# A change to a kernel

A Trainium2 kernel in raw Bass. Each change is traced through the code before it is run; then its result is given, and at the end why.

## The inputs

From the reference program:

~~~python
D_MODEL = 1024
BATCH = 1
SEQ = 1024
DEPTH = 2
RG_WIDTH = D_MODEL // 2
RG_BLOCKS = 8
RG_BLOCK = RG_WIDTH // RG_BLOCKS
CONV_WIDTH = 4
RG_C = 8.0
GLA_HEADS = 4
GLA_VDIM = D_MODEL // 2
GLA_KDIM = GLA_VDIM // 2
GLA_HK = GLA_KDIM // GLA_HEADS
GLA_HV = GLA_VDIM // GLA_HEADS
GLA_LOWRANK = 16
GLA_GATE_TAU = 16.0
GLA_CHUNK = 64
EVEN_IN = 2 * RG_WIDTH + 2 * GLA_KDIM + 2 * GLA_VDIM + GLA_LOWRANK
MIX_WIDTH = RG_WIDTH + GLA_VDIM
FOX_HEADS = 16
FOX_HD = D_MODEL // FOX_HEADS
FOX_BLOCK = 128
ODD_IN = 4 * D_MODEL + FOX_HEADS
D_FF = 4 * D_MODEL
N_EVEN = (DEPTH + 1) // 2
N_ODD = DEPTH // 2
ALPHA = (2 * DEPTH) ** 0.25
BETA = (8 * DEPTH) ** -0.25
LN_EPS = 1e-5
RMS_EPS = 1e-6
DEPTH_2 = 1
D_MIX = D_MODEL
D_A = D_MIX // 2
D_B = D_MIX - D_A
HEADS_A = 4
HEAD_DIM_A = D_A // HEADS_A
HEADS_B = 8
CHUNK = 128
CONV_B_WIDTH = 31
D_FF_2 = 2816
CONV_F_WIDTH = 3
D_IN = 2 * D_A + 2 * D_B
DEEPNORM_ALPHA = (2.0 * DEPTH_2) ** 0.25
_first_inputs = second_inputs
def setup_inputs(seed=0):
    out = dict(first_inputs(seed))
    for name, value in second_inputs(seed + 1).items():
        if name != "x":
            out[name + "_2"] = value
    return out
def setup_inputs(seed=0):
    import zlib
    import numpy as np
    out = dict(_drawn_inputs(seed))
    spreads = {}
    factors = {'ev_conv_b': 2.803,
     'ev_rg_ba': 44.453,
     'ev_rg_bx': 31.743,
     'ev_gla_w_up': 2.748,
     'ev_gla_b_up': 8.0,
     'ev_gla_norm_g': 6.141,
     'od_b_f': 32.28,
     'od_q_norm_g': 8.0,
     'od_k_norm_g': 8.0,
     'mlp_b1': 3.722,
     'mlp_b2': 2.675,
     'ln1_g_2': 2.69}
    for name, (base, spread) in spreads.items():
        noise = np.random.default_rng([zlib.crc32(name.encode()), seed]).standard_normal(out[name].shape)
        drawn = base * np.exp(spread * noise) if base else spread * noise
        out[name] = __import__('jax').numpy.asarray(drawn.astype(out[name].dtype))
    for name, factor in factors.items():
        out[name] = (out[name] * factor).astype(out[name].dtype)
    return out
~~~

## The kernel

This version passes the check below. Parts that the changes do not touch are left out, as marked.

~~~python
from contextlib import ExitStack, contextmanager
import numpy as np
import concourse.bass as bass
from concourse import mybir
F32 = mybir.dt.float32
F32R = mybir.dt.float32r
ALU = mybir.AluOpType
ACT = mybir.ActivationFunctionType
P = 128
D = 1024
SEQ = 1024
HALF = 512
NK = D // P
NT = SEQ // P
# ... lines 15 to 22 left out
GLA_CHUNK = 64
# ... lines 24 to 27 left out
class Tally:
# ... lines 29 to 36 left out
    def wait_at(self, k):
# ... lines 38 to 41 left out
        elif self.per == 0:
# ... lines 43 to 84 left out
class Plan:
    def __init__(self):
        self.phases, self.order = {}, []
        self.items = self.tiles = 0
        self.slot_need = {}
        self.after = {}
        self.raw_last = {}
    def add(self, name, count, tiles, items, lead=0):
# ... lines 93 to 96 left out
        if items == 0:
            ph["first"] = []
            for j, (_, last, slot, _) in enumerate(tiles):
# ... lines 100 to 102 left out
                elif slot == 0:
# ... lines 104 to 106 left out
                last_by_slot[slot] = last
            self.tiles += T
            self.phases[name] = ph
            self.order.append(ph)
# ... lines 111 to 120 left out
        for j, (_, last, slot, _) in enumerate(tiles):
# ... lines 122 to 129 left out
            last_by_slot[slot] = last
# ... lines 131 to 139 left out
        for slot, last in last_by_slot.items():
            self.slot_need[slot] = self.items + (count - 1) * items + last + 1
        self.items += count * items
        for j in range(T):
            self.raw_last[j % NRAW] = self.tiles + (count - 1) * T + j
        self.tiles += count * T
        self.phases[name] = ph
        self.order.append(ph)
    def claim(self, slots):
        for s in slots:
            self.slot_need[s + 1] = self.items
NSLOT, NRAW = 9, 2
RES_DVE = {1: 4, 2: 2, 3: 4, 4: 0}
RESID_STEPS = (1, 3)
SHARED_NORMS = (1, 3, 5)
XH, XA = {}, {}
for _n in range(1, 6):
    for _t in range(8):
        _to = XA if _n in SHARED_NORMS and _t in (2, 3) else XH
        _to[_n, _t] = len(_to) + 1
FL_SLOT = 9
END_POOL = 3
FF_PLAIN = 2
FF_ROUNDS = D_FF2 // P - FF_PLAIN
FF_DOWN = D_FF2 // P // 2
FF_SLOT = {"p1": (0, 0), "p2": (0, 1), "p6": (1, 0), "p5": (3, 0), "p7": (2, 0), "p3": (2, 1), "p4": (3, 1)}
# ... lines 166 to 171 stand in the diff
def res_pool(n):
    return NT + NT * n - res_dve(n)
def transposition_order():
    norm = lambda n: ([("u", n, 0, k) for k in range(NK)] + [("x", n, i) for i in range(4)] +
                      [("u", n, 1, k) for k in range(NK)])
    gate = lambda g: [("g", g, i) for i in range(2)]
    out = [("u", 0, h, k) for h in range(2) for k in range(NK)] + gate(0) + gate(1)
    out += norm(1) + norm(2) + gate(2) + gate(3) + norm(3) + norm(4)
    out += [("w", 0), ("s", 0)] + [(s, h, i) for h in range(2) for s in "cd" for i in range(4)]
    out += [("u", 5, h, k) for h in range(2) for k in range(NK)]
    return out
BY_BLOCK = [[(4 * h + t, m) for t in range(4) for m in range(2)] for h in range(2)]
BY_COLUMN = [[(4 * h + t, m) for m in range(2) for t in range(4)] for h in range(2)]
OUT_UNITS = BY_BLOCK[0] + BY_BLOCK[1]
def odd_step(p, i):
    n = p + 1
    if p == 7:
        units = [("o", 6, (8 + 2 * i + j) % 16) for j in range(2)]
    elif i >= 5:
        units = [] if p == 6 else [("o", p, j) for j in (8 + 2 * (i - 5), 9 + 2 * (i - 5))]
    elif p == 0:
        units = []
    else:
        units = [("o", p - 1, j) for j in ((14, 15) if i == 0 else (2 * i - 2, 2 * i - 1))]
# ... lines 196 to 213 left out
for _i, _key in enumerate(OD_LAST):
    OD_BANK.append((0, 1, 5, 6, 7)[_i % 5] if _i < 10 else (0, 1, 5)[_i % 3])
    OD_USES.append(_key)
OD_AT = {key: i for i, key in enumerate(OD_USES)}
# ... lines 218 to 226 left out
def qk_at(name, n, h):
    order = [("k", 0), ("q", 0), ("q", 1), ("k", 1)] if n == 0 else [("q", 1), ("k", 1), ("k", 0), ("q", 0)]
    return 4 * n + order.index((name, h)) + 1
# ... lines 230 to 240 left out
SP_AT = {key: i for i, key in enumerate(SP_ITEMS)}
SP_A = {key: i for i, key in enumerate([k for k in SP_ITEMS if k[0] in "buv"])}
# ... lines 243 to 276 left out
EV_AT = {key: i for i, key in enumerate(EV_ITEMS)}
EV_A = {key: i for i, key in enumerate([k for k in EV_ITEMS if k[0] in ("x", "y", "ga", "gx", "z", "zu", "q", "k", "v", "g", "o")])}
T_AT = {key: i for i, key in enumerate(transposition_order())}
T_BANK, T_BEFORE = [], []
for _i, _key in enumerate(transposition_order()):
# ... lines 282 to 284 left out
    elif _key[:2] == ("d", 0):
        T_BANK.append(4 + _key[2] % 2)
    elif _key[:2] in (("c", 1), ("d", 1)):
# ... lines 288 to 291 left out
def build(nc, A, out):
    ctx = ExitStack()
    with ctx:
        base = 16512
        end = nc.sbuf_usable_end
        def at(name, shape, offset, dt=F32):
            size = int(np.prod(shape[1:])) * 4
            assert offset + size <= end, (name, offset + size, end)
            return nc.alloc_sbuf_tensor_at(name, shape, dt, offset=offset)
        KB = 1024
        X = at("X", [P, NT, D], base)
# ... lines 303 to 344 left out
        def S(name):
            name = PAST[name][0] if name in PAST else name
            if name not in sems:
                sems[name] = ctx.enter_context(nc.semaphore(name))
            return sems[name]
# ... lines 350 to 379 left out
        def tile_row(w, k_of):
            return lambda it, r: [(view3(r, 1), rows2(w, k_of(it), 1, 0, D))]
        def tile_t(w, k0, starts):
            w_ = 256 // len(starts)
            return lambda it, r: [(view3(r, 4)[:, :, i * w_:(i + 1) * w_],
                                   w.rearrange("(k p) m -> p k m", p=P)[:, k0:k0 + 4, bass.ds(s(it), w_)])
                                  for i, s in enumerate(starts)]
        ev_in, ev_out = A["ev_w_in"][0], A["ev_w_out"][0]
        od_in, od_out = A["od_w_in"][0], A["od_w_out"][0]
        def plan_even():
            tiles = []
            row = lambda r: (r[:, :], GROW[:, :])
            def tile(src, last, gate=None):
                tiles.append((src, EV_AT[last], len(tiles) % 3, gate))
            def column(m0, last):
                tile(tile_m(ev_in, lambda it: m0), last)
            def row_tile(k, last):
                tile(tile_row(ev_out, lambda it: k), last, row)
# ... lines 398 to 431 left out
        def plan_odd():
            def tile(name, p, src, slot, last, gate=None):
                odd_at[name, p] = len(odd_tiles)
                odd_tiles.append((src, ("od_w", OD_AT[last] + 1), slot, gate))
            def column(name, p, m0, slot, last):
                tile(name, p, tile_m(od_in, lambda it: m0), slot, last)
            column("k", 0, D, 3, ("k", 0, 1))
            column("q", 0, 0, 0, ("q", 0, 1))
            column("v", 0, 2 * D, 1, ("v", 0, 1))
            column("g", 0, 3 * D, 2, ("g", 0, 0))
            tile("fl", 0, tile_m(od_in, lambda it: 4 * D, 16), FL_SLOT, ("f", 0, 1))
            for p in range(8):
                n = p + 1
                if p < 7:
                    column("q", n, n * P, 0, ("q", n, 0))
                    column("k", n, n * P + D, 3 - p % 2, ("k", n, 0))
                if p:
                    column("g", p, p * P + 3 * D, 1, ("g", p, 0))
                tile("o", p, tile_row(od_out, lambda it, p=p: p), 3 - p % 2, ("o", p, 7 if p < 7 else 15),
                     lambda r: (r[:, :], GROW[:, :]))
                if p < 7:
                    column("v", n, n * P + 2 * D, 1, ("v", n, 1))
            plan.slot_need[FL_SLOT] = plan.slot_need[8]
            plan.add("odd", 1, odd_tiles, 0)
        def plan_spatial():
            w_in, w_out = A["w_in_2"], A["w_out_2"]
            tiles = []
            def tile(src, last):
                tiles.append((src, SP_AT[last], len(tiles) % 4))
            def rows(k0, mh, last):
                for k in (k0, k0 + 2):
                    tile(lambda it, r, k=k: [(view3(r, 2), rows2(w_out, k, 2, mh * 512, 512))], last)
# ... lines 464 to 484 left out
        GROW = at("GROW", [P, D], top + 8 * KB)
# ... lines 486 to 497 left out
        XG = {n: at(f"XG{n}", [P, D], a) for n, (a, _) in rows_at.items()}
        XB = {n: at(f"XB{n}", [P, D], b) for n, (_, b) in rows_at.items()}
        PROW = at("PROW", [P, n_ptile, P], scr[3])
        ADM = [at(f"ADM{i}", [P, HALF], scr[8] + (16 + 2 * i) * KB) for i in range(2)]
        ADMS = at("ADMS", [P, 2, HALF], top + 4 * KB)
        HH = at("HH", [P, 4, HALF], scr[8], F32R)
        HL = at("HL", [P, 4, HALF], scr[8] + 8 * KB, F32R)
        f0 = scr[4]
        US2H, US1H, US3H = (at(f"US{n}H", [P, 4, HALF], f0 + a * KB, F32R) for n, a in ((2, 0), (1, 16), (3, 32)))
        US2L, US1L, US3L = (at(f"US{n}L", [P, 4, HALF], f0 + a * KB, F32R) for n, a in ((2, 8), (1, 24), (3, 40)))
        RS2, RS1, RS3 = (at(f"RS{n}", [P, 4, HALF], f0 + a * KB) for n, a in ((2, 8), (1, 24), (3, 40)))
        RS4 = at("RS4", [P, 4, HALF], f0 + 16 * KB)
        FZ = at("FZ", [P, 4, 2 + HALF], f0 + 48 * KB)
        GG = at("GG", [P, 2, 2 + HALF + 6], f0 + 48 * KB)
        GV = at("GV", [P, 2 + SEQ], f0 + 48 * KB + 8 * (2 + HALF + 6))
        ZZ = {(0, 0): GG[:, 0, 0:2 + HALF], (0, 1): GG[:, 1, 0:2 + HALF], (1, 0): GV[:, 0:2 + HALF], (1, 1): GV[:, HALF:2 + SEQ]}
        FO = [at(f"FO{i}", [P, HALF], f0 + 48 * KB + 8288 + 2 * KB * i) for i in range(2)]
        LG = at("LG", [P, 256], f0 + 48 * KB + 8288 + 4 * KB)
        LB = at("LB", [P, 256], f0 + 48 * KB + 8288 + 5 * KB)
        FPH = {n: at(f"FPH_{n}", [P, HALF], scr[s] + 4 * KB * i, F32R) for n, (s, i) in FF_SLOT.items()}
        FPL = {n: at(f"FPL_{n}", [P, HALF], scr[s] + 4 * KB * i + 2 * KB, F32R) for n, (s, i) in FF_SLOT.items()}
        FPR = {n: at(f"FPR_{n}", [P, HALF], scr[s] + 4 * KB * i + 2 * KB) for n, (s, i) in FF_SLOT.items() if n in ("p7", "p4")}
        FT1, FT2 = (at(f"FT{i}", [P, HALF], scr[1] + (2 + 2 * i) * KB) for i in (1, 2))
        FRAW = at("FRAW", [P, 2, SEQ], scr[0])
        FSH = [at(f"FSH{i}", [P, 2, SEQ], a, F32R) for i, a in enumerate((f0 + 16 * KB, u0))]
        FSL = [at(f"FSL{i}", [P, 2, SEQ], a + 8 * KB, F32R) for i, a in enumerate((f0 + 16 * KB, u0))]
        WDH = [[at(f"WDH{i}{t}", [P, D], f0 + (32 * i + 8 * t) * KB, F32R) for t in range(2)] for i in range(2)]
        WDL = [[at(f"WDL{i}{t}", [P, D], f0 + (32 * i + 8 * t + 4) * KB, F32R) for t in range(2)] for i in range(2)]
        WASTE = at("WASTE", [P, D], f0 + 32 * KB)
        ffd = nc.dram_tensor("ffn_gated", [D_FF2, SEQ], F32, kind="Internal").ap()
        w_up, w_down = A["w_up_2"], A["w_down_2"]
        e0 = scr[3]
        XC = at("XC", [P, SEQ], e0)
        YG = [at(f"YG{i}", [P, SEQ], e0 + (8, 4)[i] * KB) for i in range(2)]
        GR = at("GR", [P, SEQ], e0 + 12 * KB)
        HS = at("HS", [P, SEQ], e0 + 12 * KB)
        GI = at("GI", [P, SEQ], e0 + 16 * KB)
        TH = at("TH", [P, SEQ], e0 + 20 * KB)
        AA = at("AA", [P, SEQ], e0 + 24 * KB)
        XR = at("XR", [P, 3 + SEQ], e0 + 28 * KB)
        MH = at("MH", [P, SEQ], e0 + 37 * KB, F32R)
        ML = at("ML", [P, SEQ], e0 + 41 * KB, F32R)
        ADR = [at(f"ADR{i}", [P, D], e0 + (33, 45, 49)[i] * KB) for i in range(3)]
        WGA = at("WGA", [P, P], e0 + 53 * KB)
        WGX = at("WGX", [P, P], e0 + 53 * KB + 512)
        ADRS = [at(f"ADRS{i}", [P, D], (e0 + 54 * KB, top)[i]) for i in range(2)]
        ADS = [[at(f"ADS{g}{i}", [P, 4, D], u0 + (32 * i + 16 * g) * KB) for i in range(2)] for g in range(2)]
        ADSS = [ADRS[1], GROW]
        B = [at(f"B{i}", [P, SEQ], e0 + 4 * KB * i) for i in range(7)]
        ATT = at("ATT", [P, 2, NT, P], e0)
        ZL = at("ZL", [16, SEQ], e0 + 28 * KB)
        CHM = at("CHM", [P, HALF], e0 + 32 * KB)
        VT = at("VT", [P, NT, 256], e0 + 34 * KB)
        STT_ = at("STT", [P, 16, P], e0 + 42 * KB)
        GMH = [at(f"GMH{i}", [P, SEQ], e0 + (16, 20)[i] * KB, F32R) for i in range(2)]
        GML = [at(f"GML{i}", [P, SEQ], e0 + (24, 54)[i] * KB, F32R) for i in range(2)]
        OO = [at(f"OO{i}", [P, HALF], a) for i, a in enumerate((e0 + 50 * KB, e0 + 52 * KB, e0 + 58 * KB, top + 6 * KB))]
# ... lines 555 to 560 left out
        W2R = [at(f"W2R{i}", [P, D], scr[3] + 4 * KB * i) for i in range(2)]
        ring_at = [scr[8], scr[8] + 8 * KB, scr[8] + 16 * KB, scr[4]]
        HCH, HCL, WCH, WCL = ([at(f"{n}{r}", [P, HALF], ring_at[r] + 2 * KB * i, F32R) for r in range(4)]
                              for i, n in enumerate(("HCH", "HCL", "WCH", "WCL")))
# ... lines 565 to 599 left out
        VR, NMR = (at(n, [P, 16], s0 + 64640 + 64 * i) for i, n in enumerate(("VR", "NMR")))
        LBR, LBN = (at(n, [P, 4], s0 + 64768 + 32 * i) for i, n in enumerate(("LBR", "LBN")))
        BSX = [at(f"BSX{i}", [P, P], a) for i, a in enumerate((names["BLK"], names["MASKA"], names["IDENTR"], s0 + 64832))]
# ... lines 603 to 613 left out
        def _(pe):
# ... lines 615 to 629 left out
            def three(out, parts, signal=None):
                for i, (wh, wl, xh, xl) in enumerate(parts):
# ... lines 632 to 639 left out
            def half(h):
                return slice(h * HALF, (h + 1) * HALF)
# ... lines 642 to 669 left out
            def out_item(b, tb, mh, parts, signal=None):
                o = PS[:, b * HALF:(b + 1) * HALF]
                x = slice((tb % 4) * P, (tb % 4 + 1) * P)
                for i, (wh, wl, xh, xl) in enumerate(parts):
# ... lines 674 to 677 left out
            def out_rows(rows, halves=(0, 1), between=None):
                for h in halves:
                    for i, (tb, mh) in enumerate(BY_BLOCK[h]):
# ... lines 681 to 685 left out
            def t_bank(key):
# ... lines 687 to 690 left out
                elif before is not None:
                    pe.wait_ge(S("t_free"), T_AT[before] + 1)
                return bank(T_BANK[i])
            def t_u(n, h, *ks):
                for k in ks:
# ... lines 696 to 700 left out
                    for t in range(4):
                        mm = pe.transpose(b[:, t * P:(t + 1) * P], X[:, 4 * h + t, k * P:(k + 1) * P], IDENT[:, :])
# ... lines 703 to 717 left out
            def ada_columns(sums, col, b=7):
                ada_sum.take()
                for i, s in enumerate(sums):
# ... lines 721 to 739 left out
            def seven_products(last_up):
# ... lines 741 to 772 left out
                with rounds(pe, ROUNDS_S - 1, (w1, 2), (a_free, 4), (d_free, 28), (wc, 7), (hc, 7)):
                    for i, (m, h) in enumerate(QUARTERS):
# ... lines 775 to 777 left out
            def mlp(l):
# ... lines 779 to 788 left out
                def down(quad, h, first, take=0):
                    banks = []
                    for q in range(2):
                        if first:
                            h_ready.take(2)
                        if take:
                            w_ready.take(take)
                        for j, (tb, mh) in enumerate(quad):
                            if q == 0:
                                banks.append(d_bank())
                            b = banks[j]
                            x = slice((tb % 4) * P, (tb % 4 + 1) * P)
                            t = tiles[4 + 2 * mh + q]
                            for k in range(2):
                                c = slice(k * HALF, (k + 1) * HALF)
                                i = 2 * q + k
                                last = i == 3
                                pe.matmul(bank(b), HH[:, i, x], t[0][:, c], start=(i == 0), stop=False)
                                pe.matmul(bank(b), HL[:, i, x], t[0][:, c], start=False, stop=False)
                                mm = pe.matmul(bank(b), HH[:, i, x], t[1][:, c], start=False, stop=last)
                            if last:
                                mm.then_inc(done, 1)
# ... lines 811 to 813 left out
                q0, q1 = BY_COLUMN[0][0:4], BY_COLUMN[0][4:8]
# ... lines 815 to 822 left out
                down(q0, 0, True, 1)
                t_u(n, 1, 4, 5)
                down(q1, 0, False, 1)
# ... lines 826 to 829 left out
                down(BY_COLUMN[1][0:4], 1, True)
                down(BY_COLUMN[1][4:8], 1, False)
                if l == 0:
                    pe.wait_ge(S("t_free"), T_AT["u", 1, 1, 7] + 1)
                    with rounds(pe, 6, (w_ready, 8), (a_free, 8), (d_free, 16), (h_ready, 8), (ada_sum, 2)) as it:
                        for h in range(2):
                            for i in range(4):
                                up(i, h)
                            for g in range(2):
                                down(BY_COLUMN[h][4 * g:4 * g + 4], h, g == 0, 1 - h)
# ... lines 840 to 844 left out
                    down(BY_BLOCK[0][0:4], 0, True)
                    down(BY_BLOCK[0][4:8], 0, False)
                    pe.wait_ge(S("mod_ready"), 5)
                else:
# ... lines 849 to 852 left out
                    down(BY_COLUMN[0][0:4], 0, True, 1)
                    down(BY_COLUMN[0][4:8], 0, False, 1)
# ... lines 855 to 862 left out
                down(BY_BLOCK[1][0:4], 1, True)
                t_u(n + 1, 0, 6, 7)
                down(BY_BLOCK[1][4:8], 1, False)
            h_ready = Tally(pe, S("h_ready"), 2)
            def even():
# ... lines 868 to 900 left out
                for c in range(4):
# ... lines 902 to 922 left out
                    elif c:
# ... lines 924 to 1035 left out
            def odd(fresh):
# ... lines 1037 to 1089 left out
                def scores(s, part):
# ... lines 1091 to 1096 left out
                    elif tb == 3 and p:
# ... lines 1098 to 1100 left out
                    for i, (a, b) in enumerate(((QH, KH), (QH, KL), (QL, KH))):
# ... lines 1102 to 1107 left out
                def turn_probs(s, h):
# ... lines 1109 to 1112 left out
                    for b in range(tb + 1):
# ... lines 1114 to 1119 left out
                        elif b == tb:
# ... lines 1121 to 1205 left out
            def spatial(fresh):
# ... lines 1207 to 1263 left out
                for c0 in (0, 2):
                    for h in range(2):
                        for c in (c0, c0 + 1):
                            for m in range(2):
# ... lines 1268 to 1273 left out
                                elif h == 0 and i == 1:
                                    t_rows(4, 2, 3)
                                    t_u(4, 1, 0, 1)
                                elif h == 0 and i == 2:
                                    t_u(4, 1, 2, 3)
                                elif h == 0 and i == 3:
# ... lines 1280 to 1325 left out
            def ffn(fresh):
# ... lines 1327 to 1340 left out
                    for k in range(4):
                        if r == 0 and name in made:
                            pe.wait_ge(*past(made[name], k + 1))
                        w = slice(k * P, (k + 1) * P)
                        pe.matmul(bank(b), wh[:, w], xh[:, k0 + k, c], start=start and k == 0, stop=False, skip_group_check=True)
                        pe.matmul(bank(b), wh[:, w], xl[:, k0 + k, c], start=False, stop=False, skip_group_check=True)
                        mm = pe.matmul(bank(b), wl[:, w], xh[:, k0 + k, c], start=False, stop=(k == 3), skip_group_check=True)
                    mm.then_inc(S("fp_mm"), 1)
                def round_(r):
                    b = r % 2
                    if r >= 2:
                        pe.wait_ge(*past("fp_c", 4 * (r - 1)))
                    product(r, "p1", b, True)
                    if r:
                        pe.wait_ge(*past("fp_d", 3 * (r - 1) + 1))
                    product(r, "p2", 6, True)
                    pe.wait_ge(*past("fp_c", 4 * r + 1))
                    product(r, "p6", b, False)
                    if r:
                        pe.wait_ge(*past("fp_d", 3 * r))
                    product(r, "p5", 7, True)
                    pe.wait_ge(*past("fp_c", 4 * r + 2))
                    product(r, "p7", b, False)
                    pe.wait_ge(*past("fp_c", 4 * r + 3))
# ... lines 1365 to 1374 stand in the diff
                        else:
                            pe.wait_ge(*past("fd_add", n - 7))
                        o = bank(FD_BANK[n % 8])
                        x = slice(tb * P, (tb + 1) * P)
                        wh, wl = WDH[s][mh], WDL[s][mh]
                        pe.wait_ge(*past("fd_w", 2 * j + 2 if h or order != BY_COLUMN[0] else 2 * j + mh + 1))
                        for k in range(2):
                            if i == 0:
                                pe.wait_ge(*past("fd_lo", 4 * j + 2 * h + k + 1))
                            c = slice(k * HALF, (k + 1) * HALF)
                            pe.matmul(o, FSH[s][:, k, x], wh[:, c], start=(k == 0), stop=False)
                            pe.matmul(o, FSL[s][:, k, x], wh[:, c], start=False, stop=False)
                            mm = pe.matmul(o, FSH[s][:, k, x], wl[:, c], start=False, stop=(k == 1))
                        mm.then_inc(S("fd_mm"), 1)
                up(0, 0, fresh)
                up(0, 1)
                t_u(5, 1, 0, 1)
                up(0, 2, None, {2: (2,), 5: (3,)})
                up(0, 3, None, {2: (4,), 5: (5,)})
                t_u(5, 1, 6, 7)
                for m in range(4):
                    up(1, m, fresh if m == 0 else None)
                assert turn["a"] % NA == 0
                a_free.wait_at(NA - 1)
                for r in range(FF_ROUNDS):
# ... lines 1400 to 1409 stand in the diff
            mlp(1)
            spatial(4)
            ffn(5)
        @block.scalar
        def _(act):
            gd = Tally(act, S("gemm_done"))
            chain = Chain(act, S("act_chain"))
            mine = Tally(act, S("a_free"), NA)
            turn = [0]
            half = lambda h: slice(h * HALF, (h + 1) * HALF)
            col = lambda t, j: t[:, j:j + 1]
            def a_bank():
                gd.take()
                turn[0] += 1
                return bank((turn[0] - 1) % NA)
            def settle():
                act.sem_inc(S("turns"), 1)
            def free(ins):
                ins.then_inc(S("a_free"), 1)
                mine.skip()
            ada_step = Tally(act, S("ada_step"), 6 * NK)
            ada_row = lambda l, j, k, n: A["ada_w"][l, j].rearrange("(k p) m -> p k m", p=P)[:, k:k + n, :]
            def block_stds(h):
                act.wait_ge(S("nv"), nv_done[0] + 1)
# ... lines 1434 to 1437 left out
            def squares(t, waste, sem, count):
                act.wait_ge(S(sem), count)
                chain.done(act.activation(waste, X[:, t, :], ACT.Square, bias=MV8[:, t, 0:1], scale=-1.0,
                                          accum_out=MV8[:, t, 1:2]))
            def root(out, squared):
                act.activation(out, squared, ACT.Sqrt, bias=EPSL[:, :], scale=1.0 / D).then_inc(S("ns"), 1)
            def share_norm(n):
                act.wait_ge(S("nmr"), SHARED_NORMS.index(n) + 1)
                for t in (2, 3):
                    act.activation(X[:, t, :], X[:, t, :], ACT.Identity, bias=NMX[:, t:t + 1],
# ... lines 1448 to 1508 left out
            def even():
# ... lines 1510 to 1514 left out
                def issue(*js):
                    for j in js:
# ... lines 1517 to 1520 left out
                        m = 2 * D if r == 0 else (r - 1) * D
                        act.dma_start(ADR[j % 3][:, :], src[:, k, m:m + D]).then_inc(S(f"ada_in{j % 3}"), 16)
# ... lines 1523 to 1553 left out
                def scale_x(*ts):
                    for t in ts:
                        act.activation(X[:, t, :], X[:, t, :], ACT.Copy, scale=ALPHA_1).then_inc(S("x_ready"), 1)
# ... lines 1557 to 1668 left out
            def seven_products():
# ... lines 1670 to 1672 left out
                w_src = (W2R[0][:, 0:HALF], W2R[1][:, 0:HALF], SUMW[:, :], W2R[0][:, HALF:D], SUMW[:, :],
                         W2R[1][:, HALF:D], SUMW[:, :])
# ... lines 1675 to 1815 left out
            def odd():
# ... lines 1817 to 1844 left out
                def v_out(key):
# ... lines 1846 to 1849 left out
                    elif n:
# ... lines 1851 to 1928 left out
                for s in range(64):
# ... lines 1930 to 1938 left out
                    elif i == 5 and p < 7:
                        round_qk("k", p + 1, 1)
                    elif i == 7 and p < 7:
                        load_nf(p + 1, 0)
                    elif i == 1 and p:
# ... lines 1944 to 1946 left out
                    elif i == 0 and p:
# ... lines 1948 to 2088 left out
            def ffn():
# ... lines 2090 to 2120 left out
                src = {"p1": RAW[0][:, 0:HALF], "p2": RAW[0][:, HALF:D], "p3": RAW[1][:, HALF:D], "p6": FT2[:, :],
# ... lines 2122 to 2151 left out
                def f_hi(j):
# ... lines 2153 to 2155 left out
                    elif j >= 2:
# ... lines 2157 to 2230 left out
                for j in range(1, FF_DOWN):
                    f_hi(j)
                def end_normed(t):
                    act.wait_ge(S("end_r"), t + 1)
                    act.activation(X[:, t, :], X[:, t, :], ACT.Identity, bias=NMX[:, t:t + 1],
                                   scale=RS[:, t:t + 1]).then_inc(S("end_x"), 1)
                for t in range(NT):
                    squares(t, WASTE[:, :], "end_mean", t + 1)
# ... lines 2239 to 2248 left out
        def _(dve):
# ... lines 2250 to 2274 left out
            def add_x(order, between=None):
                for i, (tb, mh) in enumerate(order):
                    b = d_bank()
                    x = X[:, tb, half(mh)]
# ... lines 2279 to 2281 left out
            def stats(*tbs, each=False):
                mine.wait_at(0)
                for tb in tbs:
                    for e in range(2):
                        ins = dve.bn_stats(BST8[:, tb, 6 * e:6 * e + 6], X[:, tb, half(e)])
# ... lines 2287 to 2291 left out
            def added(tb, mh, b):
                x = X[:, tb, half(mh)]
                return dve.tensor_tensor_reduce(out=x, in0=b, in1=x, scale=1.0, scalar=0.0, op0=ALU.add, op1=ALU.add,
                                                accum_out=BST8[:, tb, mh:mh + 1])
            def mean(tb, sem, count, signal):
                dve.wait_ge(S(sem), count)
                dve.tensor_scalar(MV8[:, tb, 0:1], BST8[:, tb, 0:1], BST8[:, tb, 1:2], 1.0 / D, ALU.add, ALU.mult)\
                    .then_inc(S(signal), 1)
            def half_stats(tb, e):
                mine.wait_at(-1)
                return dve.bn_stats(BST8[:, tb, 6 * e:6 * e + 6], X[:, tb, half(e)])
            def both_stats(tb):
                for e in range(2):
                    ins = dve.bn_stats(BST8[:, tb, 6 * e:6 * e + 6], X[:, tb, half(e)])
# ... lines 2306 to 2315 left out
            def xhat(n, h):
# ... lines 2317 to 2322 left out
                for t in range(4 * h, 4 * h + 4):
                    if (n, t) in XH:
                        x = X[:, t, :]
# ... lines 2326 to 2341 left out
            def resid(n, *tbs):
                dve.wait_ge(S("t_free"), T_AT["x", n, 3] + 1)
                for t in tbs:
                    x = X[:, t, :]
# ... lines 2346 to 2424 left out
            def even():
# ... lines 2426 to 2464 left out
                def rows(c, *halves):
                    for h in halves:
                        gd.wait_at(EV_AT["r", c, 8 * h])
                        ev_add("r", c, BY_BLOCK[h], 8 * h)
# ... lines 2469 to 2472 left out
                def ev_add(m, c, order, first=0, between=None):
                    for i, (tb, mh) in enumerate(order):
                        b = ev_bank((m, c, first + i))
                        x = X[:, tb, half(mh)]
# ... lines 2477 to 2479 left out
                def row_stats(i):
                    if i % 2:
                        mine.wait_at(0)
                        for e in range(2):
                            ins = dve.bn_stats(BST8[:, i // 2, 6 * e:6 * e + 6], X[:, i // 2, half(e)])
# ... lines 2485 to 2529 left out
                for p in range(2):
# ... lines 2531 to 2537 left out
                    last = v16(B[1])[:, :, 63:64].broadcast_to([P, 16, GLA_CHUNK])
                    dve.tensor_tensor(v16(B[4]), last, v16(B[1]), ALU.subtract).then_inc(S("gl"), 1)
# ... lines 2540 to 2605 left out
                    def second_half(i):
# ... lines 2607 to 2609 left out
                        elif i == 2:
                            normed(2)
                        elif i == 3:
                            normed(3)
                        elif i == 4:
                            low_o(2)
                        elif i == 5:
# ... lines 2617 to 2619 left out
                    ev_add("R", p, BY_BLOCK[0], 0, second_half)
                    if p == 0:
                        ev_add("R", p, BY_BLOCK[1], 8)
# ... lines 2623 to 2625 left out
                ev_add("R", 1, BY_BLOCK[1][0:2], 8)
# ... lines 2627 to 2629 left out
                ev_add("R", 1, BY_BLOCK[1][2:8], 10, lambda i: blocks_with_rows.get(i + 2, lambda: None)())
# ... lines 2631 to 2643 left out
            X11, X12, X21, X22 = (X[:, 4 * i:4 * i + 4, half(j)] for i, j in QUARTERS)
# ... lines 2645 to 2649 left out
            def seven_products():
# ... lines 2651 to 2682 left out
                def regular(i):
# ... lines 2684 to 2686 left out
                    elif f is not None:
                        low(f)
                def final(i):
                    if SUMS_AT.get(i) not in (0, 1):
                        regular(i)
                    if i == 15:
                        merge(X21, X22)
# ... lines 2694 to 2701 left out
                products(final)
            def mlp(l):
# ... lines 2704 to 2725 left out
                add_x(BY_COLUMN[0][0:4])
                ul(n, 1, 4, 5)
                add_x(BY_COLUMN[0][4:8])
# ... lines 2729 to 2733 left out
                add_x(BY_COLUMN[1])
                if l == 0:
                    with rounds(dve, 6, (gd, 24), (mine, 16), (hh_ready, 8), (ada_in[0], 128), (ada_in[1], 128),
                                (ada_step, 16)):
                        for h in range(2):
# ... lines 2739 to 2742 left out
                            add_x(BY_COLUMN[h])
# ... lines 2744 to 2753 left out
                if l == 0:
                    for i in range(4):
                        low(i)
                    add_x(BY_BLOCK[0][0:4])
                    stats(0, 1)
                    add_x(BY_BLOCK[0][4:8])
                    stats(2, 3)
                else:
# ... lines 2762 to 2775 left out
                    add_x(BY_COLUMN[0][0:4])
                    mine.wait_at(0)
                    for t in range(4):
                        dve.bn_stats(BST8[:, t, 0:6], X[:, t, half(0)])
                    add_x(BY_COLUMN[0][4:8], between=lambda i: half_stats(i - 1, 1) if i else None)
                    mine.wait_at(0)
                    chain.done(dve.bn_stats(BST8[:, 3, 6:12], X[:, 3, half(1)]))
# ... lines 2783 to 2794 left out
                add_x(BY_BLOCK[1][0:4])
                stats(4, 5)
                ul(n + 1, 0, 6, 7)
                add_x(BY_BLOCK[1][4:8])
                stats(6, 7)
                af.skip(64)
            def odd():
# ... lines 2802 to 2864 left out
                def out_unit(key):
# ... lines 2866 to 2870 left out
                    x = X[:, tb, half(mh)]
# ... lines 2872 to 2904 left out
                for s in range(64):
# ... lines 2906 to 2916 left out
                    elif i == 0 and p:
# ... lines 2918 to 2925 left out
                    elif i == 1 and p:
# ... lines 2927 to 2930 left out
                    def between():
                        if i == 4:
                            out_lo(p, 1)
                        elif i == 0 and p:
# ... lines 2935 to 2959 left out
            def spatial():
# ... lines 2961 to 2970 left out
                def conv(c0, h, between):
                    mine.wait_at(0)
                    for i in range(2 * CONV_B):
# ... lines 2974 to 2977 left out
                        elif h:
                            dve.wait_ge(S("sp_cx"), c0 + i + 1)
                        elif c0 and i == 0:
# ... lines 2981 to 3014 left out
                def inverse(r, m, mean, sem, h):
                    dve.wait_ge(S(f"{sem}_std"), h + 1)
                    chain.done(dve.reciprocal(r, r))
                    dve.scalar_tensor_tensor(out=m, in0=mean, scalar=-1.0, in1=r, op0=ALU.mult, op1=ALU.mult)\
                        .then_inc(S(f"{sem}_r"), 1)
                def v_inverse(h):
                    inverse(VR[:, :], NMR[:, :], MV[:, :, 0], "va", h)
                def conv_inverse(h):
                    inverse(LBR[:, :], LBN[:, :], MVB[:, :, 0], "lb", h)
# ... lines 3024 to 3058 left out
                def add(s, h, i):
                    mh, t = i // 4, i % 4
                    x = X[:, 4 * h + t, half(mh)]
                    free(dve.tensor_tensor(x, sp_bank((s, h, mh, t)), x, ALU.add))
                def y0_mean(t, behind):
                    mine.wait_at(-behind)
                    dve.tensor_scalar(MV8[:, t, 0:1], BST8[:, t, 0:1], BST8[:, t, 1:2], 1.0 / D, ALU.add, ALU.mult)\
# ... lines 3066 to 3114 left out
            def ffn():
# ... lines 3116 to 3152 left out
                b11, b21, b12, b22 = RAW[0][:, 0:HALF], RAW[0][:, HALF:D], RAW[1][:, 0:HALF], RAW[1][:, HALF:D]
# ... lines 3154 to 3195 left out
                def residual(i):
                    q, step = i // 4, i % 4
                    x = X[:, 4 * (step % 2):4 * (step % 2) + 4, q * 256:(q + 1) * 256]
# ... lines 3199 to 3206 left out
                    dve.scalar_tensor_tensor(out=x, in0=b, scalar=ALPHA_2, in1=x, op0=ALU.mult, op1=ALU.add)\
                        .then_inc(S("x5"), 1)
                def f_lo(j, h, k):
                    n = 4 * j + 2 * h + k + 1
                    dve.wait_ge(*past("fd_hi", n))
                    dve.tensor_tensor(FSL[j % 2][:, k, half(h)], FRAW[:, k, half(h)],
                                      FSH[j % 2][:, k, half(h)].bitcast(F32), ALU.subtract).then_inc(S("fd_lo"), 1)
                fd_start = past("fd_add", 0)[1]
                added_to = Tally(dve, S("fd_add"), fd_start)
                def fd_bank():
                    n = added_to.n - fd_start
                    dve.wait_ge(*past("fd_mm", n + 1))
                    return bank(FD_BANK[n % 8])
                def fd_free(ins):
                    ins.then_inc(S("fd_add"), 1)
                    added_to.skip()
                def inverse(t):
                    ns.take()
                    r = RS[:, t:t + 1]
                    chain.done(dve.reciprocal(r, r))
                    if t < END_POOL:
                        dve.scalar_tensor_tensor(out=NMX[:, t:t + 1], in0=MV8[:, t:t + 1, 0], scalar=-1.0, in1=r,
                                                 op0=ALU.mult, op1=ALU.mult).then_inc(S("end_r"), 1)
                def end_mean(t, behind):
# ... lines 3231 to 3239 stand in the diff
                                                        op0=ALU.subtract, op1=ALU.mult))
                    dve.scalar_tensor_tensor(out=x, in0=x, scalar=RS[:, t:t + 1], in1=XB[6][:, :],
                                             op0=ALU.mult, op1=ALU.add).then_inc(S("y_ready"), 1)
                xhat(5, 1)
                first_conv(0, 0)
                ul(5, 1, 0, 1)
                first_conv(0, 1)
                ul(5, 1, 2, 3, 4, 5)
                first_conv(0, 2)
                ul(5, 1, 6, 7)
                first_conv(0, 3)
                for k in range(4):
                    s2_raw(k)
                first_f(0, 0)
                first_f(0, 1)
                for k in range(4):
                    s4_raw(k)
                first_conv(1, 0)
                first_conv(1, 1)
                t1_t2(0)
                first_conv(1, 2)
                first_f(1, 0)
                first_conv(1, 3)
                for k in range(4):
# ... lines 3264 to 3271 left out
                for r in range(FF_ROUNDS):
# ... lines 3273 to 3275 left out
                    sum_(r, 2, 0, 0, 6, 1)
                    dve.wait_ge(*past("fp_d", 3 * r + 1))
                    fch.done(dve.tensor_copy(GG[:, 1, 0:2], GG[:, 0, HALF:HALF + 2]))
                    if r:
                        gated(r - 1, 1)
                    conv(r, 0, 0, 1, 1)
                    if r + 1 < FF_ROUNDS:
                        t1_t2(r + 1)
                    if 2 <= r < 2 + FF_RES // 2:
                        residual(2 * r - 4)
                        residual(2 * r - 3)
                    sum_(r, 5, 1, 1, r % 2, 3)
                    if r + 1 < FF_ROUNDS:
                        t3(r + 1)
                    sum_(r, 6, 1, 0, 7, 2)
                    if r == _R:
                        f_lo(0, 0, 0)
                        f_lo(0, 0, 1)
                    conv(r, 1, 0, 2, 2)
                    conv(r, 1, 1, 3, 3)
                    gated(r, 0)
                f_lo(0, 1, 0)
                f_lo(0, 1, 1)
# ... lines 3299 to 3335 stand in the diff
            even()
            mlp(0)
            odd()
            mlp(1)
            spatial()
            ffn()
        @block.sync
        def _(sp):
            xin = A["x"].rearrange("a (t p) d -> p (a t) d", p=P)
            ada = A["ada_w"][0, 0].rearrange("(k p) m -> p k m", p=P)
            def first_columns(g):
                for k in range(NK):
                    src = ada[:, k, 0:2 * D].rearrange("p (a b c) -> p a b c", a=2, b=2)[:, :, g, :]
                    sp.dma_start(ADS[g][k // 4][:, k % 4, :].rearrange("p (a c) -> p a c", a=2), src)\
                        .then_inc(S(f"ada0_in{g}{ada_tile(k)[0]}"), 16)
            def ffn_loads():
                sent = [0, 0]
                def raw_b(r):
                    if r == 0:
                        sp.wait_ge(S("w_ready"), PH["ffn"]["W"] + 4)
                    else:
                        sp.wait_ge(*past("fp_lo", 7 * (r - 1) + 6))
                    sp.dma_start(view3(RAW[1], NK), cols(w_up, (r + FF_PLAIN) * P + D_FF2)).then_inc(S("f_rb"), 16)
                def raw_a(r):
# ... lines 3360 to 3415 left out
                for j in range(2, FF_DOWN):
                    if j == FF_DOWN - 1:
# ... lines 3418 to 3424 left out
            sp.dma_start(X[:, 0:4, :], xin[:, 0:4, :]).then_inc(S("x_in0"), 16)
            small_loads = [(BF[:, :], A["od_b_f"].rearrange("a h -> h a"))]
            small_loads += [(QKG[64 * e:64 * e + 64, i:i + 1], A[n].rearrange("a h -> h a"))
                            for i, n in enumerate(("od_q_norm_g", "od_k_norm_g")) for e in range(2)]
# ... lines 3429 to 3431 left out
            for ph in plan.order:
# ... lines 3433 to 3442 left out
                def load(it, *js):
                    for j, (src, _, _, _) in enumerate(ph["tiles"]):
                        if js and j not in js:
                            continue
                        if j == 2 and ph["name"] == "even":
                            first_columns(1)
                            sp.dma_start(X[:, 4:8, :], xin[:, 4:8, :]).then_inc(S("x_in1"), 16)
# ... lines 3450 to 3458 left out
                        elif v > 0:
# ... lines 3460 to 3493 left out
                elif ph["count"] > 1:
# ... lines 3495 to 3499 left out
            for dst, name in ((XG[6], "ln2_g_2"), (XB[6], "ln2_b_2")):
                sp.dma_start(dst[:, :], A[name].unsqueeze(0).broadcast_to([P, D])).then_inc(S("row6_in"), 16)
            orow = out.rearrange("a (t p) d -> (a t) p d", p=P)
            for i, t in enumerate(END_ORDER):
# ... lines 3504 to 3507 left out
                sp.dma_start(orow[t], X[:, t, :]).then_inc(S("out_done"), 16)
            sp.wait_ge(S("out_done"), 16 * NT)
        @block.gpsimd
        def _(pool):
# ... lines 3512 to 3531 left out
            def resid(n, first=None, count=NT):
                pool.wait_ge(S("t_free"), T_AT["x", n, 3] + 1)
                first = RES_DVE[n] if first is None else first
                for t in range(first, min(first + count, NT)):
                    if t == 4:
                        pool.wait_ge(S("t_free"), T_AT["u", n, 1, NK - 1] + 1)
                    x = X[:, t, :]
                    for c in pieces(D):
                        ins = pool.tensor_tensor(x[:, c], x[:, c], XG[n][:, c], ALU.mult)
                    px.done(ins)
                    for c in pieces(D):
# ... lines 3543 to 3548 left out
            def seven_products(split):
# ... lines 3550 to 3552 left out
                b11, b12 = W2R[0][:, 0:HALF], W2R[0][:, HALF:D]
                b21, b22 = W2R[1][:, 0:HALF], W2R[1][:, HALF:D]
                t = SUMW[:, :]
                src = (b11, b21, t, b12, t, b22, t)
                def column(m):
# ... lines 3558 to 3562 left out
                    for c in pieces(D):
# ... lines 3564 to 3624 left out
            def ffn_weights():
                src = {"p1": RAW[0][:, 0:HALF], "p2": RAW[0][:, HALF:D], "p3": RAW[1][:, HALF:D], "p6": FT2[:, :],
# ... lines 3627 to 3646 left out
                def down_tile(j, t):
# ... lines 3648 to 3655 left out
                    for c in pieces(D):
# ... lines 3657 to 3677 left out
                for j in range(FF_DOWN):
                    for t in range(2):
                        down_tile(j, t)
            for ph in plan.order:
                T = len(ph["tiles"])
                def split(it, after=0, js=range(99)):
                    for j, (src, _, slot, gate) in enumerate(ph["tiles"]):
# ... lines 3685 to 3692 left out
                        if ph["items"]:
# ... lines 3694 to 3702 left out
                            elif v > 0:
# ... lines 3704 to 3731 left out
                if ph["count"] > 1:
                    per = [16 * sum(len(t[0](0, RAW[0])) for j, t in enumerate(ph["tiles"]) if j % NRAW == i)
# ... lines 3734 to 3740 left out
            pool.wait_ge(S("row6_in"), 32)
            for t in range(END_POOL):
                pool.wait_ge(S("end_x"), t + 1)
                x = X[:, t, :]
# ... lines 3745 to 3769 left out
~~~

## The check

Each version is built for the chip and then run in the instruction-level simulator with its race detector on. The run must end, and the outputs must be finite and agree with the reference within bounds. A version can fail by a data race, a semaphore race, a deadlock, NaN or inf, wrong values, a read of memory that it has not written, or a refusal by the build. The simulator fills memory that was never written with NaN and refuses most reads of bytes that still belong to an earlier tile.

## Change 1, to the kernel above

~~~diff
--- before.py
+++ after.py
@@ -166,6 +166,8 @@
 FF_ORDER = ("p1", "p2", "p6", "p5", "p7", "p3", "p4")
 FF_NTH = {name: i + 1 for i, name in enumerate(FF_ORDER)}
 FF_RES = 16
+FF_HALVES = [(j, h) for j in range(FF_DOWN - 2) for h in range(2)]
+FF_HALVES += [(FF_DOWN - 2 + j, h) for h in range(2) for j in range(2)]
 END_ORDER = [3, 0, 1, 2, 4, 5, 6, 7]
 def res_dve(n):
     return sum(RES_DVE[i] for i in range(1, n + 1))
@@ -1365,10 +1367,10 @@
                     product(r, "p3", 7, False)
                     pe.wait_ge(*past("fp_d", 3 * r + 2))
                     product(r, "p4", b, False)
-                def down(j, h, order):
+                def down(n0, j, h, order):
                     s = j % 2
                     for i, (tb, mh) in enumerate(order):
-                        n = 16 * j + 8 * h + i
+                        n = n0 + i
                         if n < 8:
                             name, count = FD_ENTRY[n]
                             pe.wait_ge(*past(name, count))
@@ -1400,10 +1402,8 @@
                     if r == 1:
                         a_free.wait_at(NA)
                     round_(r)
-                for j in range(FF_DOWN):
-                    last = j == FF_DOWN - 1
-                    for h in range(2):
-                        down(j, h, (BY_BLOCK if last else BY_COLUMN)[h])
+                for q, (j, h) in enumerate(FF_HALVES):
+                    down(8 * q, j, h, BY_BLOCK[1] if q == len(FF_HALVES) - 1 else BY_COLUMN[h])
             even()
             mlp(0)
             odd(2)
@@ -3231,9 +3231,11 @@
                     added_to.wait_at(-behind)
                     dve.tensor_scalar(MV8[:, t, 0:1], BST8[:, t, 0:1], BST8[:, t, 1:2], 1.0 / D, ALU.add, ALU.mult)\
                         .then_inc(S("end_mean"), 1)
-                def end_add(h, i):
-                    tb, mh = BY_BLOCK[h][i]
+                def end_add(tb, mh):
                     fd_free(added(tb, mh, fd_bank()))
+                def plain_add(tb, mh):
+                    x = X[:, tb, half(mh)]
+                    fd_free(dve.tensor_tensor(x, fd_bank(), x, ALU.add))
                 def final(t):
                     x = X[:, t, :]
                     chain.done(dve.scalar_tensor_tensor(out=x, in0=x, scalar=MV8[:, t, 0:1], in1=XG[6][:, :],
@@ -3299,37 +3301,30 @@
                 conv(_R, 0, 1, 4, 4)
                 gated(_R, 1)
                 dve.wait_ge(*past("x5", FF_RES))
-                for j in range(FF_DOWN - 1):
-                    for h in range(2):
-                        for i, (tb, mh) in enumerate(BY_COLUMN[h]):
-                            x = X[:, tb, half(mh)]
-                            fd_free(dve.tensor_tensor(x, fd_bank(), x, ALU.add))
-                            if h and i % 2:
-                                f_lo(j + 1, i // 4, i // 2 % 2)
-                for i in range(8):
-                    end_add(0, i)
+                for j, h in FF_HALVES[:-3]:
+                    for i, (tb, mh) in enumerate(BY_COLUMN[h]):
+                        plain_add(tb, mh)
+                        if (h or j == FF_DOWN - 2) and i % 2:
+                            f_lo(j + 1, i // 4, i // 2 % 2)
+                for i, (tb, mh) in enumerate(BY_COLUMN[0]):
+                    end_add(tb, mh)
+                    if i >= 5:
+                        end_mean(i - 5, 1)
+                end_mean(3, 0)
+                for i, (tb, mh) in enumerate(BY_COLUMN[1]):
+                    plain_add(tb, mh)
+                    if i in (0, 1, 3, 5):
+                        inverse((i + 1) // 2)
+                dve.wait_ge(S("row6_in"), 32)
+                final(3)
+                for i, (tb, mh) in enumerate(BY_BLOCK[1]):
+                    end_add(tb, mh)
                     if i in (2, 4, 6):
-                        end_mean(i // 2 - 1, 1)
-                    elif i == 5:
-                        inverse(0)
-                    elif i == 7:
-                        inverse(1)
-                        end_mean(3, 0)
-                for i in range(8):
-                    end_add(1, i)
-                    if i == 0:
-                        inverse(2)
-                    elif i in (2, 4, 6):
                         end_mean(i // 2 + 3, 1)
-                        if i == 2:
-                            inverse(3)
-                    elif i == 3:
-                        dve.wait_ge(S("row6_in"), 32)
-                        final(3)
-                    elif i == 5:
+                    if i == 4:
                         inverse(4)
+                        final(4)
                 end_mean(7, 0)
-                final(4)
                 for t in range(5, NT):
                     inverse(t)
                     final(t)
~~~

### Trace

1. The diff, hunk by hunk:
   - Constants: adds `FF_HALVES`, a list of (j, h) pairs.
   - PE `down`: takes `n0`, and `n = n0 + i`. This touches `FD_BANK[n % 8]`, `fd_add`, `fd_mm`, `fd_w`, `fd_lo`, `FSH/FSL[s]` and `WDH/WDL[s]`.
   - PE driver: walks `FF_HALVES`, with `BY_BLOCK[1]` only for the last half.
   - DVE helpers: `end_add(tb, mh)` replaces the indexed form, and `plain_add` is new.
   - DVE driver: new order of adds, `f_lo`, `end_mean`, `inverse` and `final`, touching X, BST8, MV8, RS, NMX, `end_mean` and `row6_in`.
   - ACT, SP and Pool have no hunk.

2. The list by hand. D_FF2 = 2816, 2816 // 128 = 22, so FF_DOWN = 11. The first line gives (0,0), (0,1), …, (8,0), (8,1), 18 entries. The second gives (9,0), (10,0), (9,1), (10,1), for q = 18 to 21. All 22 pairs appear once, so every output block still gets all eleven contributions. What changes is that (10,0) now runs before (9,1).

3. Do PE and DVE agree on n and banks? PE gives q the range 8q to 8q+7, ending at 175. DVE counts through `added_to.n - fd_start`. For q = 0 to 18 both use `BY_COLUMN[h]`. At q = 19, n = 152 to 159, both use `BY_COLUMN[0]`. At q = 20, n = 160 to 167, both use `BY_COLUMN[1]`. At q = 21, n = 168 to 175, both use `BY_BLOCK[1]`. PE waits `past("fd_add", n - 7)`, meaning the add of n − 8 is done, so a bank is drained before reuse. The first trip has n0 = 0, so n < 8 still uses `FD_ENTRY[n]`. Pairing holds.

4. Is `f_lo` for j = 10 early enough, since (10,0) comes sooner? The condition `h or j == FF_DOWN - 2` with odd i gives, during (0,1), f_lo(1,0,0), (1,0,1), (1,1,0), (1,1,1). During (8,1) it gives the four of j = 9, and during (9,0) the four of j = 10, with counts 41 to 44. PE for (10,0) waits for 41 and 42, for (9,1) for 39 and 40, and for (10,1) for 43 and 44. The increment order matches. `f_lo` at (9,0), i = 1, waits for `fd_hi` 41. The body of `f_hi` is mostly left out; in both orders j = 8 is finished at n = 143, so refilling slot 0 for j = 10 needs no half that has moved later. No cycle shows here.

5. Weights for (10,0): slot 0, and `2 * j + mh + 1` gives 21 for mh = 0 and 22 for mh = 1, because the order is `BY_COLUMN[0]`. For (9,1), h = 1 gives 20. Pool makes the tiles in order `for j … for t`, so the counts name the right tiles. Slot 1 must now stay intact until (9,1) is done, that is, through n = 167. Previously it was dead after n = 159, before the last tile's adds began.

6. Does anything else write slot 1 in that longer life? `WDH` is placed at `f0 + (32 * i + 8 * t) * KB`, so WDH[1][0] occupies f0 + 32 KB to f0 + 36 KB. `WASTE = at("WASTE", [P, D], f0 + 32 * KB)` is [128, 1024] of 4-byte elements, 4 KB per partition. The two are the same bytes. The writer is ACT: `squares(t, WASTE[:, :], "end_mean", t + 1)`, whose activation output is `waste`.

7. When may ACT write WASTE for t = 0? Ahead of its write, `squares` has one wait, `act.wait_ge(S(sem), count)`, here `end_mean` ≥ 1. It is preceded in ACT's program by `f_hi(j)` up to j = 10, and the loop over t opens directly with `squares`. Now `end_mean(0, 1)` is issued at q = 19, i = 5, after the add of n = 157. That add waited on `past("fd_mm", 158)`, so items up to n = 157 have finished on PE.

8. Which PE reads remain? Items n = 160 to 163 are (9,1) with mh = 0, as `BY_COLUMN[1]` begins (4,0), (5,0), (6,0), (7,0). They read `wh = WDH[1][0]` as the moving operand in two of the three matmuls for each k. Nothing carries `fd_mm` 161 to 164 to the DVE before it raises `end_mean` to 1. Even `end_mean(3, 0)` follows only the add of n = 159, so it covers `fd_mm` up to 160.

9. Could PE be forced ahead instead? Its bank waits at n = 160 to 163 are `fd_add` 153 to 156, which allow it to run early but do not make ACT wait for it. Could `f_hi(10)` carry the order? Item n = 160 lies after (10,0), which needs `fd_lo` 41, which itself needs `fd_hi` 41. A wait inside `f_hi(10)` on its first piece for n = 163 would be circular. A wait in a later piece of `f_hi(10)` is no escape either: `f_lo` at (9,0), i = 7, needs `fd_hi` 44 and stands ahead of the add of n = 152, which the bank wait at n = 160 requires. So no `f_hi` wait can close the order.

10. Likely timing: an item takes six 512-column matmuls, about 1.3 µs at the warm gap of roughly 216 ns stated for TensorE. A PSUM add of 512 elements is about 0.66 µs by the VectorE table in the Trainium skill. PE sets the pace, the DVE follows closely, and ACT can write the squares before or during n = 160 to 163. The engines are independent processors ordered only by semaphores, as the architecture overview states, so the overlap is real as well as unordered. If the write lands first, the weights of block 9 become squared deviations.

11. Remaining DVE places. At q = 19, tile 0's second half is added at i = 4 and `end_mean(0, 1)` waits for all but the latest add, which covers it. Tiles 1 and 2 follow at i = 6 and 7, and `end_mean(3, 0)` waits for everything. `inverse((i + 1) // 2)` for i = 0, 1, 3, 5 gives 0, 1, 2, 3. In the last half, tile 4 is complete at i = 1 and its mean is at i = 2; 5 and 6 follow at i = 4 and 6, then 7. The mean order 0 to 7 matches the t + 1 counts.

12. `inverse(3)` formerly followed `end_mean(4)` and now precedes it. ACT's order of `squares` and `root` is in lines left out, so a stall there is neither shown nor excluded. `final(3)` keeps its `row6_in` wait, and `final(4)` comes after it. New operands have the same form as before: one PSUM bank input and one SBUF input on the DVE.

13. Weighing: sums, banks and counts pair up. The fault is the longer life of WDH[1][0] against ACT's scratch WASTE in the same bytes. ACT's write at `end_mean` 1 and PE's reads at n = 160 to 163 have no ordering wait in either direction, on any schedule. The forecast is a data race in SBUF, reported ahead of the wrong values it could also cause.

Verdict before the run: it fails with a data race (chance of passing: 4 in 100).

### Result

The version read memory that it had not written, or went out of bounds.

~~~text
RuntimeError: Attempt to read data for sbuf tensor WDH10_166 (id: 123) accessed memory that's potentially conflicting with
  - WASTE_172 (line 302, 
~~~

## Trying a fix

Steps 6 to 9 already found it: `WDH10` in the message is `WDH[1][0]`, read for the items n = 160 to 163, and `WASTE` is ACT's square scratch in the same bytes. The message is cut after "(line 302,". ACT must wait until item 163 is done, `fd_mm` 164.

~~~diff
--- before.py
+++ after.py
@@ -2235,4 +2235,5 @@
                     act.activation(X[:, t, :], X[:, t, :], ACT.Identity, bias=NMX[:, t:t + 1],
                                    scale=RS[:, t:t + 1]).then_inc(S("end_x"), 1)
+                act.wait_ge(*past("fd_mm", 16 * FF_DOWN - 12))
                 for t in range(NT):
                     squares(t, WASTE[:, :], "end_mean", t + 1)
~~~

16 * 11 - 12 = 164 covers the last read of `WDH[1][0]`. Items 160 to 163 need adds only up to `fd_add` 156 and `fd_lo` 40, all reachable without ACT's squares, so the wait closes no cycle. Two risks remain: `past` must be visible in the scalar block, which is likely, and `inverse(3)` now precedes `end_mean(4)`, which deadlocks if the left-out ACT lines take the root one tile late. Chance of passing: 79 in 100.

The patched version passed the check.

The run confirms that waiting for `fd_mm` 164 clears the failure and that neither named risk occurred; the patched version was not run on a chip. The patch cures the fault. It gives up the overlap of ACT's first squares with items 160 to 163, and `inverse(0)` holds the adds from n = 161 behind it. "Need adds only up to `fd_add` 156 and `fd_lo` 40" is false: PE first passes (10,0), which needs `fd_lo` 42, and the add behind `fd_add` 153 stands after `fd_lo` 44 on the DVE. Both need `fd_hi` only up to 44, which ACT's `f_hi(10)` gives before the new wait.

## Why change 1 failed

The deciding rule is the check's own: most reads of bytes now held by another tile are refused, this one among them. The message names `WASTE` as the tile in conflict, and the refusal goes away when nothing but ACT's squares is held back: ACT's write had come before PE's last read of `WDH[1][0]`.

In the passing kernel block 9 ended at n = 159, and the first `end_mean` followed the add of n = 162, which waits for `fd_mm` 163. On a chip (not run) the engines are ordered only by semaphores, so squares could replace weights and spoil the sums.

The trace in hindsight. The cause was found: steps 5 to 9 give the tile, the bytes, the writer and the items n = 160 to 163, and their counts hold on recount. Step 13 went wrong: "The forecast is a data race in SBUF, reported ahead of the wrong values it could also cause." It weighed a race only against wrong values and assumed, without checking, that the race detector would speak first.

The check prints a third outcome: the simulator "refuses most reads of bytes that still belong to an earlier tile". Step 10 had already placed ACT's write before or during those reads. Step 10's "If the write lands first, the weights of block 9 become squared deviations" describes the chip; in this simulator the read is refused instead.

Step 12 left open a stall at the earlier `inverse(3)`. The patched version keeps that order and ran to the end.

To carry over. When a reordering lengthens a buffer's life, compare its byte range with every tile that can be written between its fill and the new last read, and order each overlapping write after that read or place one of the two tiles on other bytes. If another tile's write is likely to land before the late read, this simulator may refuse the read instead of reporting a race.
